# A change to a kernel

A Trainium2 kernel in raw Bass. Each change is traced through the code before it is run; then its result is given, and at the end why.

## The inputs

From the reference program:

~~~python
D_MODEL = 1024
BATCH = 1
SEQ = 512
DEPTH = 2
HEAD_DIM = 64
D_RNN = D_MODEL // 2
H_RNN = D_RNN // HEAD_DIM
RNN_BLOCK = D_RNN // H_RNN
CONV_W = 4
RG_C = 8.0
H_FOX = (D_MODEL // 2) // HEAD_DIM
FOX_W = H_FOX * HEAD_DIM
H_SB = D_MODEL // HEAD_DIM
SB_W = H_SB * HEAD_DIM
D_FF = 11 * D_MODEL // 4
Q_BLOCK = 128
RMS_EPS = 1e-6
N_EVEN = (DEPTH + 1) // 2
N_ODD = DEPTH // 2
HY_IN = 2 * D_RNN + 3 * FOX_W + H_FOX
HY_MIX = D_RNN + FOX_W
DEPTH_2 = 1
GRID_W = 64
CTX_LEN = 256
CHUNK = 128
RET_HEADS = 4
RET_DK = 128
RET_DV = 128
ML_HEADS = 4
ML_DH = 128
RET_W = RET_HEADS * RET_DK
RET_VW = RET_HEADS * RET_DV
ML_W = ML_HEADS * ML_DH
N_ML_GATES = 4 * ML_HEADS
FFN_HIDDEN = -((-8 * D_MODEL) // (3 * 256)) * 256
ROPE_BASE = 10000.0
EPS = 1e-6
IN_WIDTHS = (RET_W, RET_W, RET_VW, RET_VW, ML_W, ML_W, ML_W, ML_W, N_ML_GATES, D_MODEL, D_MODEL)
IN_COLS = sum(IN_WIDTHS)
_drawn_inputs = setup_inputs
def setup_inputs(seed=0):
    out = dict(first_inputs(seed))
    for name, value in second_inputs(seed + 1).items():
        if name != "x":
            out[name + "_2"] = value
    return out
def setup_inputs(seed=0):
    import zlib
    import numpy as np
    out = dict(_drawn_inputs(seed))
    spreads = {}
    factors = {'rg_gate_b': 8.0,
     'fox_qk_norm': 4.487,
     'b_ada_2': 2.796,
     'norm1_gain_2': 7.507,
     'norm2_gain_2': 8.0,
     'final_gain_2': 2.834}
    for name, (base, spread) in spreads.items():
        noise = np.random.default_rng([zlib.crc32(name.encode()), seed]).standard_normal(out[name].shape)
        drawn = base * np.exp(spread * noise) if base else spread * noise
        out[name] = __import__('jax').numpy.asarray(drawn.astype(out[name].dtype))
    for name, factor in factors.items():
        out[name] = (out[name] * factor).astype(out[name].dtype)
    return out
~~~

## The kernel

This version passes the check below. Parts that the changes do not touch are left out, as marked.

~~~python
from contextlib import ExitStack
import numpy as np
import concourse.bass as bass
from concourse import mybir
P = 128
D, S, SC = 1024, 512, 256
KT = D // P
FF = 2816
FT = FF // P
UNIT = 2048
UC = 256
FOXH, SBH, HD = 8, 16, 64
NH = 4
TB = S // P
# ... lines 15 to 27 left out
FFN_IN, FFN_OUT = 22, 12
FFN_UNITS = FFN_IN + FFN_OUT
FFN_CHUNKS = (8, 8, 6)
U_FFN = [0, 49, 83, 133, 209]
U_HY, U_HYO, U_SB, U_SBO, U_B2, U_B2O = 34, 45, 117, 129, 167, 205
N_UNITS = 243
class Tally:
    def __init__(self, sem):
        self.sem, self.n = sem, 0
    def up(self, k=1):
        self.n += k
        return self.sem, k
    def now(self):
# ... lines 41 to 50 stand in the diff
    ("rg", "feat", 2), ("mo", "feat", 2)) for i in range(k)]
V_CTX, V_RET, V_PREP, V_ML = 9, 15, 19, 22
UP_VISITS = [v for h in range(2) for v in [("feat", (n, i)) for n in ("br", "bm") for i in range(2)] + [("up", (n, h)) for n in ("ret", "ml")]]
# ... lines 54 to 57 left out
N_NORM = {"ffn0": 0, "mix0": 1, "ffn1": 2, "ffn2": 3, "mix1": 4, "ffn3": 5, "norm1": 6, "norm2": 7, "final": 8}
N_LATE = 6
FFN_NORM = ("ffn0", "ffn1", "ffn2", "ffn3", "norm2")
def build(nc, A):
    ctx = ExitStack()
    with ctx:
        def sb(name, shape, dt=F32):
# ... lines 65 to 70 left out
        PS = ctx.enter_context(nc.psum_tensor("PS", [P, 8, 512], F32))
        XT = sb("XT", [P, KT, S])
        HH, HL = sb("HH", [P, KT, S], F32R), sb("HL", [P, KT, S], F32R)
        RAW = [sb(f"RAW{s}", [P, UNIT]) for s in range(2)]
# ... lines 75 to 79 left out
        SQT, SSACC, RINV = sb("SQT", [P, 2, S]), sb("SSACC", [P, S]), sb("RINV", [P, S])
        HT = sb("HT", [P, 2, S])
        SPT = sb("SPT", [P, 8, 12])
# ... lines 83 to 85 left out
        RCOL = sb("RCOL", [P, TB])
# ... lines 87 to 92 left out
        GH, GL, ADAW, ACC = ff["GH"], ff["GL"], ff["ADAW"], ff["ACC"]
# ... lines 94 to 97 left out
        sbm = layout("sbm", [("Q", [P, 8, S], F32), ("K", [P, 8, S], F32), ("V", [P, TB, D], F32), ("E", [P, 2, 1280], F32),
                             ("SH", [P, 2, 1280], F32R), ("SL", [P, 2, 1280], F32R), ("W", [P, 2, 1280], F32), ("TRI", [P, P], F32R),
                             ("NONE", [P, P], F32R), ("MASK", [P, P], F32R), ("EYE", [P, P], F32R)])
# ... lines 101 to 103 left out
        sby = layout("sby", [("YH", [P, 8, S], F32R), ("YL", [P, 8, S], F32R)])
# ... lines 105 to 108 left out
        b2 = layout("b2", lead + [("ROPE", [P, 2, S], F32), ("SW", [P, 2, S], F32), ("HOLE", [P, 2 * KT, SC], F32), ("CT", [P, KT, SC], F32)])
# ... lines 110 to 125 left out
        raw_loaded = [sem(f"raw_loaded{s}") for s in range(2)]
        T = {n: Tally(sem(n)) for n in (
            "vec_in", "small_in", "x_upd", "const_in", "ada_in", "ada_step", "ada_mm", "ada_mod", "mod_ready", "small", "act_step", "dve_step", "pool_step",
# ... lines 129 to 135 stand in the diff
            "rt_e", "rt_x", "rt_m", "rt_qx", "rt_q", "rt_ce", "rt_ks", "rt_st", "rt_stc", "rt_s", "rt_sm", "rt_o", "rt_out",
# ... lines 137 to 140 left out
        T["cond_ready"] = Tally(sem("cond_ready"))
# ... lines 142 to 148 stand in the diff
        Y0 = {"hy": 0, "sb": 8, "b2": 16}
        OFF = {0: 0, 1: 512, 3: 896, 2: 1024}
        def zs(h):
            return PS[:, 3 * (h % 2):3 * (h % 2) + 3, :].rearrange("p b c -> p (b c)")
# ... lines 153 to 161 left out
        DSUM = mw["KS"][:, :, :, :].rearrange("p a b c -> p (a b c)")
# ... lines 163 to 168 stand in the diff
            if k < V_RET:
# ... lines 170 to 177 left out
        @block.sync
# ... lines 179 to 184 stand in the diff
                sp.dma_start(dst[:, :, 64:P], src[:, :, P:P + 64]).then_inc(raw_loaded[slot], 16)
# ... lines 186 to 197 stand in the diff
            u1 = U_B2 + len(B2_UNITS)
            with sp.Fori(0, (N_UNITS - u1) // 2) as i:
                for s in range(2):
                    sp.wait_ge(T["w_lo"].sem, 2 * i + (u1 + s - 1))
                    load((u1 + s) % 2, 2 * i + (u1 + s))
            for t in range(0, KT, 2):
                sp.wait_ge(T["ht_ready"].sem, 8 * (N_NORM["final"] - N_LATE) + t + 2)
                sp.dma_start(A["out"][:, t:t + 2, :], XT[:, t:t + 2, :]).then_inc(*T["out_stored"].up(16))
            sp.wait_ge(*T["out_stored"].now())
        @block.gpsimd
        def _(pool):
            def const(dst, src):
                pool.dma_start(dst, src).then_inc(*T["const_in"].up(16))
            def conditioning(f):
                def half(u, h):
                    pool.dma_start(ADAW[:, :], A["w_ada"][u, :, 1024 * h:1024 * h + 1024]).then_inc(*T["ada_in"].up(16))
# ... lines 214 to 225 left out
            pool.wait_ge(T["visit_done"].sem, U_HY)
# ... lines 227 to 231 left out
            pool.wait_ge(T["visit_done"].sem, U_FFN[1])
# ... lines 233 to 235 left out
            pool.wait_ge(T["visit_done"].sem, U_SB)
            for n, (name, src) in enumerate((("TRI", "c_tri"), ("NONE", "c_negones"), ("MASK", "c_strict"))):
                const(sbm["W"][:, 0, P * n:P * n + P], A[src])
            pool.wait_ge(T["visit_done"].sem, U_FFN[3] + 1)
            const(b2["CT"][:, :, :], A["ctx"])
            pool.wait_ge(T["visit_done"].sem, U_B2)
            const(b2["ROPE"][:, :, :], A["c_rope"])
            pool.wait_ge(T["rope_done"].sem, 8)
            pool.wait_ge(T["visit_done"].sem, U_B2 + V_RET)
# ... lines 245 to 250 left out
        def _(act):
            st, sm = T["act_step"], T["small"]
            def split_hi(slot, free):
                if free is not None:
                    act.wait_ge(T["visit_done"].sem, free)
                act.activation(WH[slot][:, :], RAW[slot][:, :], ACT.Copy).then_inc(*T["w_hi"].up())
            def split(u):
# ... lines 258 to 270 stand in the diff
                act.activation(dst, src, ACT.Ln, scale=1.0 / width, bias=EPSC[:, 0:1]).then_inc(*st.up())
                act.wait_ge(*st.now())
                return act.activation(dst, dst, ACT.Exp, scale=-0.5)
            def inverse(m):
                logs_table()
                act.wait_ge(T["ss_sum"].sem, m + 1)
                root_inverse(RINV[:, :], PS[:, 4, :], D).then_inc(*T["rms_ready"].up())
            def high_x(name, t):
                act.activation(HH[:, t, :], XT[:, t, :], ACT.Copy, scale=gain_of(name, t)).then_inc(*T["hh_ready"].up())
            def norm(m, shift=None):
                inverse(m)
                if m != N_NORM["final"]:
                    high_parts(m, shift, 0, KT)
# ... lines 284 to 291 left out
            def ffn(n, shift=None, lead=None, tail=None, aside=None):
                u0, v0, m_ = U_FFN[n], U_FFN[n], N_NORM[FFN_NORM[n]]
# ... lines 294 to 301 left out
                def pair(i, first):
# ... lines 303 to 310 left out
                    if not late:
                        act.wait_ge(T["visit_done"].sem, 2 * i + v0 + 1)
# ... lines 313 to 317 left out
                with act.Fori(1, FFN_IN // 2) as i:
                    pair(i, False)
# ... lines 320 to 330 stand in the diff
                    act.wait_ge(T["ss_acc"].sem, 4 * i + (8 * (r + 1) + 2 * j))
                    act.wait_ge(T["x_upd"].sem, 4 * i + (X0 + 8 * r + 2 * j + 2))
                    for m in range(2 * (then is not None)):
                        high_x(then, 4 * i + (2 * j + m))
                    for m in range(2):
                        act.activation(SQT[:, m, :], XT[:, 4 * i + 2 * j + m, :], ACT.Square).then_inc(*T["sq_ready"].up())
                if loop:
                    with act.Fori(0, 2) as i:
                        group(i, 0)
                        group(i, 1)
                else:
                    for i in range(2):
                        group(i, 0)
                        group(i, 1)
            def feat(dst, i, b, func=ACT.Copy, scale=1.0):
# ... lines 346 to 348 left out
            def tok(dst, i, b, blocks=TB, scale=1.0):
# ... lines 350 to 382 left out
                act.wait_ge(T["evac"].sem, 4 if t0 < 4 else 6)
# ... lines 384 to 386 left out
                        act.wait_ge(T["qk_ss"].sem, t - 1)
# ... lines 388 to 391 left out
                    act.wait_ge(T["qk_ss"].sem, t + 1)
                    if t >= 2:
                        act.wait_ge(T["qk_norm"].sem, t - 1)
# ... lines 395 to 398 left out
                act.wait_ge(T["evac"].sem, 7 + i)
# ... lines 400 to 432 left out
            act.wait_ge(T["f_abs"].sem, 1)
# ... lines 434 to 442 left out
            act.wait_ge(T["c_ready"].sem, 1)
# ... lines 444 to 476 left out
            def sb_logs(h):
                E = sbm["E"][:, h % 2, :]
                act.wait_ge(T["sb_z"].sem, h + 1)
                if h >= 2:
                    act.wait_ge(T["sb_sl"].sem, h - 1)
                act.activation(E, zs(h)[:, 0:1280], ACT.Abs).then_inc(*st.up())
                act.wait_ge(*st.now())
                act.activation(E, E, ACT.Exp, scale=-1.0).then_inc(*st.up())
                act.wait_ge(*st.now())
                act.activation(E, E, ACT.Ln, bias=1.0).then_inc(*T["sb_ln"].up())
            def sb_weights(h):
                act.wait_ge(T["sb_tri"].sem, h + 1)
# ... lines 489 to 517 stand in the diff
                for t in range(KT):
# ... lines 519 to 530 left out
                            act.wait_ge(T["visit_done"].sem, U_FFN[3] + FFN_IN + 10)
# ... lines 532 to 537 left out
            def take(k):
                (name, i), b = B2_VISITS[k][1], bank(k)
                act.wait_ge(T["visit_done"].sem, U_B2 + k + 1)
                if name in ("rq", "rk"):
                    scale = P ** -0.5 if name == "rk" else 1.0
# ... lines 543 to 681 left out
        def _(dve):
            st, sm = T["dve_step"], T["small"]
            def split_lo(slot, u):
                dve.wait_ge(T["w_hi"].sem, u + 1)
# ... lines 686 to 692 stand in the diff
                ins.then_inc(*st.up())
                dve.wait_ge(*st.now())
            def low_x(m, name, t):
                dve.wait_ge(T["hh_ready"].sem, t + (8 * m + 1))
                dve.scalar_tensor_tensor(HL[:, t, :], XT[:, t, :], gain_of(name, t), f32(HH[:, t, :]), ALU.mult, ALU.subtract)\
                    .then_inc(*T["h_ready"].up())
            def norm(m, gain, shift=None):
                dve.wait_ge(T["rms_ready"].sem, m + 1)
                final = m == N_NORM["final"]
                def scaled(kt):
                    dst = XT[:, kt, :] if final else HT[:, kt % 2, :]
# ... lines 704 to 713 left out
                def tiles(k0, k1):
# ... lines 715 to 721 left out
                return tiles
            def sum_square(count, slot):
                dve.wait_ge(T["sq_ready"].sem, count + 1)
                dve.wait_ge(T["ss_acc"].sem, count)
# ... lines 726 to 732 stand in the diff
                    last = dve.tensor_scalar(dst[:, t0 + t, UC * i:UC * i + UC], PS[:, b + t // 2, UC * (t % 2):UC * (t % 2) + UC],
                                             RCOL[:, t0 + t:t0 + t + 1], None, ALU.mult)
                return last
# ... lines 736 to 753 left out
            def ffn(n, gain=None, shift=None, scale=0.5, lead=None, tail=None, aside=None):
                u0, m_ = U_FFN[n], N_NORM[FFN_NORM[n]]
# ... lines 756 to 760 left out
                        dve.wait_ge(T["rms_ready"].sem, m_ + 1)
                    if not first or n:
                        dve.wait_ge(T["g_mul"].sem, 2 * i + 22 * n)
                    dve.wait_ge(T["visit_done"].sem, 2 * i + (u0 + 1))
# ... lines 765 to 772 left out
                            dve.wait_ge(T["visit_done"].sem, 2 * i + u0 + 2)
# ... lines 774 to 804 left out
                with dve.Fori(ADA_PER, FFN_IN // 2) as i:
                    pair(i, False, False)
# ... lines 807 to 826 stand in the diff
                    dve.wait_ge(st.sem, cleared)
                    for m in range(2):
                        sum_square(4 * i + (8 * (r + 1) + 2 * j + m), m)
                if loop:
                    with dve.Fori(0, 2) as i:
                        group(i, 0)
                        group(i, 1)
                else:
                    for i in range(2):
                        group(i, 0)
                        group(i, 1)
# ... lines 838 to 841 left out
            a, e, u, l, d, t, la, sp = (SPT[:, k, :] for k in range(8))
# ... lines 843 to 869 left out
                step(dve.tensor_scalar(QKG[:, 0:1], col("qk", 0), HD ** -0.5, None, ALU.mult))
                step(dve.tensor_copy(QKG[:, 1:2], col("qk", 1)))
                dve.tensor_copy(col("ml_b", 1, rows=100)[64:100, :], col("ml_b", 1, rows=36)).then_inc(*T["mlb_in"].up())
            ffn(0, lead=start_sums)
            XC, R, I, UP = hy["XC"], hy["R"], hy["I"], hy["UP"]
# ... lines 875 to 898 left out
                dve.wait_ge(T["qk_rms"].sem, t + 1)
                dve.scalar_tensor_tensor(dst, dst, QKG[:, t // 4:t // 4 + 1], HT[:, t % 2, :], ALU.mult, ALU.mult).then_inc(*T["qk_norm"].up())
            def take(k):
                (name, i), b = HY_VISITS[k][1], hy_bank(k)
                dve.wait_ge(T["visit_done"].sem, U_HY + k + 1)
# ... lines 904 to 913 left out
            dve.wait_ge(T["rms_ready"].sem, N_NORM["mix0"] + 1)
# ... lines 915 to 919 left out
            dve.wait_ge(T["evac"].sem, 2)
# ... lines 921 to 959 left out
            dve.wait_ge(T["evac"].sem, 9)
            step(dve.tensor_scalar(F0, F0, col("fox_b", rows=8), None, ALU.add))
            dve.scalar_tensor_tensor(F1, F0, -1.0, F0, ALU.mult, ALU.max).then_inc(*T["f_abs"].up())
# ... lines 963 to 968 left out
            dve.wait_ge(T["f_ln"].sem, 1)
            step(dve.scalar_tensor_tensor(F0, F0, 0.0, F1, ALU.min, ALU.subtract))
            dve.tensor_tensor_scan(C[0:8, :], F2, F0, 0.0, ALU.mult, ALU.add).then_inc(*T["c_ready"].up())
            take(10)
            dve.wait_ge(T["c_hi"].sem, 1)
            dve.tensor_tensor(hy["CH"][:, 1, :], C, f32(hy["CH"][:, 0, :]), ALU.subtract).then_inc(*T["c_lo"].up())
            for m in range(4):
                dve.wait_ge(T["y_hi"].sem, m + 1)
                dve.tensor_tensor(HY_YL[m], XC[:, m, :], f32(HY_YH[m]), ALU.subtract).then_inc(*T["y_ready"].up())
# ... lines 978 to 990 left out
            def out_low(y, hi, lo, src):
                dve.wait_ge(T["y_hi"].sem, y)
                dve.tensor_tensor(lo, src, f32(hi), ALU.subtract).then_inc(*T["y_ready"].up())
# ... lines 994 to 1005 left out
            for k, (g, lo, j) in enumerate((("norm1", 8, 0), ("norm1", 8, 1), ("norm2", 32, 0))):
                ins = dve.scalar_tensor_tensor(CSC[:, k, :], MOD[:, lo:lo + 8, j], 1.0, col(g, 0, 8), ALU.add, ALU.mult)
                if k < 2:
# ... lines 1009 to 1058 stand in the diff
                    dve.wait_ge(T["csq"].sem, t_ + 1)
# ... lines 1060 to 1091 left out
                            dve.wait_ge(T["evac"].sem, ev(k))
# ... lines 1093 to 1099 left out
            dve.wait_ge(T["evac"].sem, ev(V_RET - 1))
# ... lines 1101 to 1217 left out
            dve.wait_ge(T["evac"].sem, ev(V_UP - 1))
# ... lines 1219 to 1235 left out
                        dve.wait_ge(T["y_hi"].sem, 16 + t + 1)
                        y = b2["RQ" if t < 4 else "MQ"][:, t % 4, :]
                        dve.tensor_tensor(po["YL"][:, t, :], y, f32(po["YH"][:, t, :]), ALU.subtract).then_inc(*T["y_ready"].up())
# ... lines 1239 to 1244 left out
                dve.wait_ge(T["evac"].sem, ev(k + 3))
# ... lines 1246 to 1249 left out
                    dve.wait_ge(T["visit_done"].sem, U_B2 + k + 5)
                    dve.tensor_tensor(HT[:, m % 2, :], PS[:, 4 + m, :], po["BG"][:, m, :], ALU.mult).then_inc(*T["up_c"].up())
                def products_ml(m):
                    dve.wait_ge(T["visit_done"].sem, U_B2 + k + 6)
# ... lines 1254 to 1279 left out
        def _(pe):
# ... lines 1281 to 1286 left out
            def feature_major(slot, xh, xl, banks, tokens=S, k0=0, n=KT, start=True, stop=True, width=UC, ready=None, by=None, m0=0,
                              w0=0):
                wh, wl = (w[slot][:, :].rearrange("p (k c) -> p k c", c=width) for w in (WH, WL))
                for k in range(n):
                    if ready is not None:
                        pe.wait_ge(by or T["h_ready"].sem, ready + k + 1)
                    for m, b in enumerate(banks):
                        c = slice(P * (m0 + m), P * (m0 + m) + P)
                        last = three(PS[:, b, 0:tokens], wh[:, w0 + k, c], wl[:, w0 + k, c], tile(xh, k0 + k, tokens), tile(xl, k0 + k, tokens),
                                     start and k == 0, stop and k == n - 1)
                return last
            def token_major(slot, xh, xl, b, blocks, t0=0):
                wh, wl = (w[slot][:, :].rearrange("p (k c) -> p k c", c=UC) for w in (WH, WL))
                for t in range(blocks):
                    out = PS[:, b + t // 2, UC * (t % 2):UC * (t % 2) + UC]
                    c = slice(P * (t0 + t), P * (t0 + t) + P)
                    for k in range(KT):
                        last = three(out, xh[:, k, c], xl[:, k, c], wh[:, k, :], wl[:, k, :], k == 0, k == KT - 1)
                return last
            def norm(m):
                pe.wait_ge(T["ss_acc"].sem, 8 * (m + 1))
                pe.matmul(PS[:, 4, :], ONES[:, :], SSACC[:, :], start=True, stop=True).then_inc(*T["ss_sum"].up())
            def rms_columns(b):
                for t in range(TB):
                    last = pe.matmul(PS[:, b, t:t + 1], RINV[:, P * t:P * t + P], IDENT[:, 0:1], start=True, stop=True)
                last.then_inc(*T["rcol_mm"].up())
            def ffn(n, aside=None):
                m = N_NORM[FFN_NORM[n]]
                u0, late = U_FFN[n], m < N_LATE
# ... lines 1316 to 1327 left out
                def pair(i, first, carry):
                    for s, banks in ((0, (0, 1)), (1, (2, 3))):
                        pe.wait_ge(T["w_lo"].sem, 2 * i + (u0 + s + 1))
                        if not first:
                            pe.wait_ge(T["g_mul" if s else "a_ready" if late else "silu_ready"].sem, 2 * i + 22 * n)
                        feature_major((u0 + s) % 2, HH, HL, banks, ready=8 * m if first and s == 0 else None)\
                            .then_inc(*T["visit_done"].up())
# ... lines 1335 to 1339 left out
                with pe.Fori(1, ADA_PER) as i:
# ... lines 1341 to 1348 stand in the diff
                        pe.wait_ge(T["w_lo"].sem, 2 * len(chunks) * i + (u + 1))
                        if g0 is not None:
# ... lines 1351 to 1357 stand in the diff
                            aside(len(chunks) * (2 * i + j) + c)
                if loop:
                    with pe.Fori(0, 2) as i:
# ... lines 1361 to 1369 stand in the diff
                    last = feature_major(u % 2, HH, HL, (b,) if kind == "gates" else (b, b + 1), ready=ready)
                elif kind == "cgates":
                    last = feature_major(u % 2, hc["HCH"], hc["HCL"], (b,), tokens=SC)
                elif kind == "tok":
                    last = token_major(u % 2, HH, HL, b, TB)
                else:
                    last = token_major(u % 2, hc["HCH"], hc["HCL"], b, 2)
                last.then_inc(*T["visit_done"].up())
# ... lines 1378 to 1381 left out
                    pe.wait_ge(T["evac"].sem, EV["hy"] + k - 1)
# ... lines 1383 to 1391 left out
                    pe.wait_ge(T["qk_sq"].sem, t + 1)
                    if t >= 2:
                        pe.wait_ge(T["qk_rms"].sem, t - 1)
# ... lines 1395 to 1397 left out
                    pe.wait_ge(T["rms_ready"].sem, N_NORM["mix0"] + 1)
# ... lines 1399 to 1416 left out
            pe.wait_ge(T["evac"].sem, EV["sb"])
# ... lines 1418 to 1429 left out
            def values(out_bank, h, v, probs, widths):
                r = slice(64 * (h % 2), 64 * (h % 2) + 64)
                for j in range(TB):
                    last = pe.matmul(PS[r, out_bank, P * j:S], v[:, j, HD * h:HD * h + HD], probs(j), start=j == 0, stop=True,
                                     skip_group_check=True)
                return last
            pe.wait_ge(T["qk_norm"].sem, 8)
            pe.wait_ge(T["c_lo"].sem, 1)
            pe.wait_ge(T["fx_const"].sem, 1)
            fox_scores(0)
            for h in range(FOXH):
# ... lines 1441 to 1451 left out
                if h >= 4 and h % 2 == 0:
                    pe.wait_ge(T["y_ready"].sem, 4 + h // 2 - 1)
                values(6 + h // 2 % 2, h, hy["V"], lambda j: hy["PT"][:, h % 2, j, 0:S - P * j], None).then_inc(*T["fx_o"].up())
            pe.wait_ge(T["y_ready"].sem, 8)
# ... lines 1456 to 1494 stand in the diff
                    for j in range(i, TB):
                        w = S - P * j
                        o = OFF[i] + P * (j - i)
                        for part in ("SH", "SL"):
# ... lines 1499 to 1526 stand in the diff
                    pe.matmul(PS[:, 0, 0:SC], ONES[:, :], SSC, start=True, stop=True).then_inc(*T["css_sum"].up())
            ffn(3, context)
# ... lines 1529 to 1537 left out
                    pe.wait_ge(T["rms_ready"].sem, N_NORM["norm1"] + 1)
                elif k >= 4:
                    pe.wait_ge(T["evac"].sem, ev(k - 4 if k < V_RET else k - 1 if V_ML <= k < V_UP else k - 2))
# ... lines 1541 to 1545 left out
            pe.wait_ge(T["evac"].sem, ev(V_RET - 1))
# ... lines 1547 to 1626 left out
                    pe.wait_ge(T["evac"].sem, ev(v - (1 if v >= V_ML else 2)))
                    pe.wait_ge(T["w_lo"].sem, u + 1)
# ... lines 1629 to 1633 left out
            pe.wait_ge(T["evac"].sem, ev(V_ML - 1))
# ... lines 1635 to 1665 left out
                pe.wait_ge(T["evac"].sem, ev(V_UP + 6 * i + 3))
                for s in range(2):
                    u = U_B2 + V_UP + 6 * i + 4 + s
                    pe.wait_ge(T["w_lo"].sem, u + 1)
                    pe.wait_ge(T["y_ready"].sem, 20 + 4 * s)
# ... lines 1671 to 1677 left out
            residual(RES["b2"], U_B2O, (8,), po["MH"], po["ML"], False, tiles=T["m_ready"].sem)
# ... lines 1679 to 1733 left out
    hy, b2, out = g["hy_w_in"][0], g["w_in_2"][0], {}
    out["w_ada"] = np.stack(_columns(g["w_ada_2"][0], 0, 6 * D))
    ffn = [_ffn_units(g["ffn_w_in"][l, k], g["ffn_w_out"][l, k]) for l in range(2) for k in range(2)]
# ... lines 1737 to 1790 left out
    arrays, A = {}, {}
    for name, a in _pack(inputs).items():
        arrays["in_" + name] = a
        A[name] = nc.dram_tensor("in_" + name, a.shape, F32, kind="ExternalInput").ap()
# ... lines 1795 to 1798 left out
~~~

## The check

Each version is built for the chip and then run in the instruction-level simulator with its race detector on. The run must end, and the outputs must be finite and agree with the reference within bounds. A version can fail by a data race, a semaphore race, a deadlock, NaN or inf, wrong values, a read of memory that it has not written, or a refusal by the build. The simulator fills memory that was never written with NaN and refuses most reads of bytes that still belong to an earlier tile.

## Change 1, to the kernel above

~~~diff
--- before.py
+++ after.py
@@ -41,10 +41,23 @@
         return self.sem, self.n
 HY_VISITS = ([("feat", (n, i)) for n in ("u", "q", "k", "gate") for i in range(2)] + [("gates", ("f", 0))]
              + [("tok", ("v", i)) for i in range(2)])
-SB_VISITS = [(kind, (n, i)) for i in range(4) for n, kind in (("q", "feat"), ("k", "feat"), ("v", "tok"))]
-def sb_halves(h):
-    v = 3 * (h // 4) + 3
-    return [[(v, 0), (v, 1)], [(v + 1, 0)], [(v + 1, 1), (v + 2, 0)], [(v + 2, 1)]][h % 4] if v < len(SB_VISITS) else []
+SB_LOADS = [("qk", 0), ("v", 0), ("qk", 1), ("qk", 2), ("v", 1), ("qk", 3), ("qk", 4), ("v", 2), ("qk", 5), ("qk", 6), ("v", 3), ("qk", 7)]
+SB_STEPS = [step for q in range(8) for step in (("q", q), ("k", q), ("v", q))]
+SB_AHEAD = [[3], [4, 5], [6], [7, 8], [9], [10, 11], [12], [13]]
+def sb_slot(k):
+    return int(SB_LOADS[k][0] == "qk") if k < len(SB_LOADS) else (k + 1) % 2
+def sb_before(k):
+    return max([j + 1 for j in range(min(k, len(SB_LOADS))) if sb_slot(j) == sb_slot(k)], default=k - 1)
+def sb_load_of(n):
+    kind, q = SB_STEPS[n]
+    return SB_LOADS.index(("v", q // 2) if kind == "v" else ("qk", q))
+def sb_ends(n):
+    kind, q = SB_STEPS[n]
+    return kind == "k" or kind == "v" and q % 2 == 1
+def sb_done(k):
+    return sum(sb_ends(n) for n in range(1 + max(n for n in range(len(SB_STEPS)) if sb_load_of(n) == k)))
+def sb_bank(n):
+    return {0: 0, 1: 1, 4: 6}.get(n, 7)
 B2_VISITS = [(kind, (n, i)) for n, kind, k in (
     ("crk", "ctok", 2), ("crv", "ctok", 2), ("cmk", "ctok", 2), ("cmv", "ctok", 2), ("cmg", "cgates", 1),
     ("rk", "feat", 2), ("rq", "feat", 2), ("rv", "tok", 2), ("mg", "gates", 1), ("mk", "feat", 2), ("mv", "tok", 2), ("mq", "feat", 2),
@@ -129,7 +142,7 @@
             "w_hi", "w_lo", "visit_done", "evac", "sq_ready", "ss_acc", "ss_sum", "rms_ready", "ht_ready", "hh_ready",
             "h_ready", "rcol_mm", "rcol_ready", "a_ready", "silu_ready", "g_scaled", "g_mul", "gelu_ready", "gh_ready", "g_ready", "out_stored",
             "xc_ready", "rg_mm", "rg_sig", "rg_at", "rg_b2", "rg_sq", "y_f32", "y_hi", "y_ready", "up_clear",
-            "qk_sq", "qk_ss", "qk_rms", "qk_norm", "f_abs", "f_ln", "c_ready", "c_hi", "c_lo", "fx_const", "sb_const", "sb_sl", "sb_half", "sb_half_out",
+            "qk_sq", "qk_ss", "qk_rms", "qk_norm", "f_abs", "f_ln", "c_ready", "c_hi", "c_lo", "fx_const", "sb_const", "sb_sl", "sb_half", "sb_taken", "qk_in",
             "fx_s", "fx_max", "fx_exp", "fx_p", "fx_t", "fx_pt", "fx_o",
             "sb_z", "sb_ln", "sb_tri", "sb_exp", "sb_o",
             "csq", "css_acc", "css_sum", "crms", "cht", "chh", "ch_ready", "rope_sw", "rope_done",
@@ -142,7 +155,7 @@
         block = ctx.enter_context(nc.Block())
         V0 = {"hy": U_HY, "sb": U_SB, "b2": U_B2}
         EV = {"hy": 0, "sb": len(HY_VISITS)}
-        EV["b2"] = EV["sb"] + len(SB_VISITS)
+        EV["b2"] = EV["sb"]
         def ev(k):
             return EV["b2"] + 1 + k - sum(kind == "up" for kind, _ in B2_VISITS[:k])
         RES = {"ffn0": 0, "hy": 1, "ffn1": 2, "ffn2": 3, "sb": 4, "ffn3": 5, "b2": 6, "ffn4": 7}
@@ -163,6 +176,12 @@
         WM = (ml["W0"], ml["W1"])
         def C0N(k):
             return ml["C0"][:, k // 2, 256 * (k % 2):256 * (k % 2) + 256]
+        def raw_need(u):
+            return 16 * (u // 2 + 1) + (32 if u % 2 else -32) * (u >= U_SBO)
+        def sb_raw(k):
+            return 16 * ((U_SB + sb_slot(k)) // 2 + sum(sb_slot(j) == sb_slot(k) for j in range(k + 1)))
+        def out_bank(r, g, m):
+            return (7, 0, 4, 5, 6, 7, 4, 5)[2 * g + m] if r == 4 else 4 + 2 * (g % 2) + m
         def hy_bank(k):
             return 2 * k if k < 4 else 4 + 2 * (k % 2)
         def bank(k):
@@ -179,6 +198,12 @@
         def _(sp):
             def load(slot, unit):
                 sp.dma_start(RAW[slot][:, :], A["weights"][unit]).then_inc(raw_loaded[slot], 16)
+            def load_pair(slot, unit, half):
+                dst = RAW[slot][:, :].rearrange("p (k c) -> p k c", c=UC)
+                for m in range(2):
+                    src = A["weights"][unit + m].rearrange("p (k c) -> p k c", c=UC)
+                    sp.dma_start(dst[:, :, P * m:P * m + P], src[:, :, P * half:P * half + P])\
+                        .then_inc(*(T["qk_in"].up(16) if m == 0 else (raw_loaded[slot], 16)))
             def load_gates(slot, unit):
                 dst, src = (t.rearrange("p (k c) -> p k c", c=UC) for t in (RAW[slot][:, :], A["weights"][unit]))
                 sp.dma_start(dst[:, :, 0:64], src[:, :, 0:64]).then_inc(*T["gates_in"].up(16))
@@ -186,12 +211,26 @@
             sp.dma_start(XT[:, :, :], A["x"]).then_inc(*T["x_upd"].up(16))
             load(0, 0)
             load(1, 1)
-            with sp.Fori(0, (U_B2 - 3) // 2) as i:
+            with sp.Fori(0, (U_SB - 3) // 2) as i:
                 for s in range(2):
                     sp.wait_ge(T["w_lo"].sem, 2 * i + s + 1)
                     load(s, 2 * i + s + 2)
-            sp.wait_ge(T["w_lo"].sem, U_B2 - 2)
-            load((U_B2 - 1) % 2, U_B2 - 1)
+            sp.wait_ge(T["w_lo"].sem, U_SB - 2)
+            load((U_SB - 1) % 2, U_SB - 1)
+            for k, (kind, q) in enumerate(SB_LOADS):
+                before = sb_before(k)
+                sp.wait_ge(T["w_lo"].sem, U_SB + before if before > 0 else U_SB - 1 + k)
+                if kind == "v":
+                    load(0, U_SB + 3 * q + 2)
+                else:
+                    load_pair(1, U_SB + 3 * (q // 2), q % 2)
+            for u in (U_SBO, U_SBO + 1):
+                sp.wait_ge(T["w_lo"].sem, U_SBO)
+                load(u % 2, u)
+            with sp.Fori(0, (U_B2 - U_SBO - 2) // 2) as i:
+                for s in range(2):
+                    sp.wait_ge(T["w_lo"].sem, 2 * i + (U_SBO + s + 1))
+                    load((U_SBO + s) % 2, 2 * i + (U_SBO + s + 2))
             for k, unit in enumerate(B2_UNITS):
                 sp.wait_ge(T["w_lo"].sem, U_B2 + k - 1)
                 (load_gates if "gates" in B2_VISITS[k][0] else load)((U_B2 + k) % 2, U_B2 + unit)
@@ -258,13 +297,26 @@
                 if u < N_UNITS:
                     if u in GATE_UNITS:
                         act.wait_ge(T["gates_in"].sem, 16 * GATE_UNITS.index(u) + 16)
-                    act.wait_ge(raw_loaded[u % 2], 16 * (u // 2 + 1))
+                    if U_SB <= u < U_SBO:
+                        sb_split(u - U_SB)
+                        return
+                    act.wait_ge(raw_loaded[u % 2], raw_need(u))
                     split_hi(u % 2, u - 1 if u >= 2 else None)
+            def sb_split(k):
+                kind, q = SB_LOADS[k]
+                if kind == "qk":
+                    act.wait_ge(T["qk_in"].sem, 16 * q + 16)
+                act.wait_ge(raw_loaded[sb_slot(k)], sb_raw(k))
+                before = sb_before(k)
+                split_hi(sb_slot(k), U_SB + sb_done(before - 1) if before > 0 else U_SB - 1 + k)
             def split_at(base, per, i, off):
                 u = base + off
+                if isinstance(i, int):
+                    split(u + per * i)
+                    return
                 free = per * i + (base + off - 1)
-                act.wait_ge(raw_loaded[u % 2], per * 8 * i + 16 * (u // 2 + 1))
-                split_hi(u % 2, free if not isinstance(free, int) or free > 0 else None)
+                act.wait_ge(raw_loaded[u % 2], per * 8 * i + raw_need(u))
+                split_hi(u % 2, free)
             def logs_table():
                 act.preload_act_table_set("natural_log_exp_and_others")
             def root_inverse(dst, src, width):
@@ -320,11 +372,11 @@
                 high_g(FFN_IN // 2 - 1)
                 if tail:
                     tail()
-                residual(RES[f"ffn{n}"], u0 + FFN_IN, 3, n < 3, ("mix0", "ffn2", "mix1", None, None)[n], aside)
-            def residual(r, u0, chunks, loop, then=None, aside=None):
+                residual(RES[f"ffn{n}"], u0 + FFN_IN, 3, n < 2, ("mix0", "ffn2", "mix1", None, None)[n], aside)
+            def residual(r, u0, chunks, loop, then=None, aside=None, ahead=0):
                 def group(i, j):
                     for c in range(chunks):
-                        if not (isinstance(i, int) and u0 + chunks * (2 * i + j) + c + 1 >= N_UNITS):
+                        if not isinstance(i, int) or ahead < u0 + chunks * (2 * i + j) + c + 1 < N_UNITS:
                             split_at(u0, 2 * chunks, i, chunks * j + c + 1)
                         if aside:
                             aside(chunks * (2 * i + j) + c)
@@ -489,29 +541,26 @@
                 if h == 0:
                     act.wait_ge(*T["sb_const"].now())
                 if h >= 2:
-                    act.wait_ge(T["sb_o"].sem, h - 1)
+                    act.wait_ge(T["sb_o"].sem, h // 2)
                 act.activation(sbm["W"][:, h % 2, :], zs(h)[:, 0:1280], ACT.Exp).then_inc(*T["sb_exp"].up())
-            def sb_out(h):
-                if h % 2:
-                    act.wait_ge(T["sb_o"].sem, h + 1)
-                    act.activation(sby["YH"][:, h // 2, :], PS[:, 6, :], ACT.Copy).then_inc(*T["y_hi"].up())
-            split(U_SB + 1)
+            def sb_out(q):
+                act.wait_ge(T["sb_o"].sem, q + 1)
+                act.activation(sby["YH"][:, q, :], PS[:, 6, :], ACT.Copy).then_inc(*T["y_hi"].up())
+            sb_split(1)
             inverse(N_NORM["mix1"])
-            split(U_SB + 2)
-            split(U_SB + 3)
+            sb_split(2)
             logs_table()
-            sb_logs(0)
-            for h in range(SBH):
-                if h + 1 < SBH:
-                    sb_logs(h + 1)
-                sb_weights(h)
-                for k, s in sb_halves(h):
-                    if s == 0:
-                        split(U_SB + k + 1)
-                if h >= 1:
-                    sb_out(h - 1)
-            sb_out(SBH - 1)
-            residual(RES["sb"], U_SBO, 1, True, "ffn3")
+            for q in range(SBH // 2):
+                sb_logs(2 * q)
+                sb_logs(2 * q + 1)
+                if q:
+                    sb_out(q - 1)
+                for k in SB_AHEAD[q]:
+                    split(U_SB + k)
+                sb_weights(2 * q)
+                sb_weights(2 * q + 1)
+            sb_out(SBH // 2 - 1)
+            residual(RES["sb"], U_SBO, 1, False, "ffn3", ahead=U_SBO + 1)
             def context_squares():
                 act.wait_ge(T["const_in"].sem, 16 * 8)
                 act.wait_ge(T["g_ready"].sem, 22 * 4)
@@ -686,7 +735,7 @@
                 dve.tensor_tensor(WL[slot][:, :], RAW[slot][:, :], f32(WH[slot][:, :]), ALU.subtract).then_inc(*T["w_lo"].up())
             def split(u):
                 if u < N_UNITS:
-                    split_lo(u % 2, u)
+                    split_lo(sb_slot(u - U_SB) if U_SB <= u < U_SBO else u % 2, u)
             def split_at(base, per, i, off):
                 split_lo((base + off) % 2, per * i + (base + off))
             def step(ins):
@@ -726,7 +775,7 @@
                 dve.tensor_tensor(SSACC[:, :], SSACC[:, :], SQT[:, slot, :], ALU.add).then_inc(*T["ss_acc"].up())
             def rms_columns():
                 dve.wait_ge(T["rcol_mm"].sem, T["rcol_ready"].n + 1)
-                dve.tensor_copy(RCOL[:, :], PS[:, 2 if T["rcol_ready"].n == 0 else 7, 0:TB]).then_inc(*T["rcol_ready"].up())
+                dve.tensor_copy(RCOL[:, :], PS[:, 2 if T["rcol_ready"].n == 0 else 5, 0:TB]).then_inc(*T["rcol_ready"].up())
                 dve.wait_ge(*T["rcol_ready"].now())
             def over_rms(dst, i, b, t0, blocks):
                 for t in range(blocks):
@@ -807,20 +856,20 @@
                 gated(FFN_IN // 2 - 1)
                 if tail:
                     tail()
-                residual(RES[f"ffn{n}"], u0 + FFN_IN, 3, n < 3, scale, ("mix0", "ffn2", "mix1", None, None)[n], aside)
-            def residual(r, u0, chunks, loop, scale, then=None, aside=None):
+                residual(RES[f"ffn{n}"], u0 + FFN_IN, 3, n < 2, scale, ("mix0", "ffn2", "mix1", None, None)[n], aside)
+            def residual(r, u0, chunks, loop, scale, then=None, aside=None, ahead=0):
                 dve.memset(SSACC[:, :], 0.0).then_inc(*st.up())
                 cleared = st.n
                 def group(i, j):
                     for c in range(chunks):
-                        if not (isinstance(i, int) and u0 + chunks * (2 * i + j) + c + 1 >= N_UNITS):
+                        if not isinstance(i, int) or ahead < u0 + chunks * (2 * i + j) + c + 1 < N_UNITS:
                             split_at(u0, 2 * chunks, i, chunks * j + c + 1)
                         if aside:
                             aside(chunks * (2 * i + j) + c)
                     dve.wait_ge(T["visit_done"].sem, 2 * chunks * i + (u0 + chunks * (j + 1)))
                     for m in range(2):
                         t = 4 * i + 2 * j + m
-                        dve.scalar_tensor_tensor(XT[:, t, :], PS[:, 4 + 2 * j + m, :], scale if isinstance(scale, float) else scale(t),
+                        dve.scalar_tensor_tensor(XT[:, t, :], PS[:, out_bank(r, 2 * i + j if isinstance(i, int) else j, m), :], scale if isinstance(scale, float) else scale(t),
                                                  XT[:, t, :], ALU.mult, ALU.add).then_inc(*T["x_upd"].up())
                     for m in range(2 * (then is not None)):
                         low_x(N_NORM[then], then, 4 * i + (2 * j + m))
@@ -1009,50 +1058,53 @@
                     step(ins)
             ins.then_inc(*T["mod_ready"].up())
             dve.wait_ge(*T["mod_ready"].now())
-            def take_half(k, s, b=None):
-                name, i = SB_VISITS[k][1]
-                if s or b is not None:
-                    dve.wait_ge(T["visit_done"].sem, U_SB + k + 1)
+            def take_step(n):
+                (kind, q), b = SB_STEPS[n], sb_bank(n)
+                if sb_ends(n):
+                    dve.wait_ge(T["visit_done"].sem, U_SB + sum(sb_ends(j) for j in range(n + 1)))
                 else:
-                    dve.wait_ge(T["sb_half"].sem, k - 2)
-                if name == "v":
-                    last = over_rms(sbm["V"], i, 7 if b is None else b, 2 * s, 2)
+                    dve.wait_ge(T["sb_half"].sem, sum(not sb_ends(j) for j in range(n + 1)))
+                if kind == "v":
+                    last = over_rms(sbm["V"], q // 2, b, 2 * (q % 2), 2)
                 else:
-                    last = dve.scalar_tensor_tensor(sbm[name.upper()][:, 2 * i + s, :], PS[:, 7 if b is None else b, :],
-                                                    HD ** -0.5 if name == "q" else 1.0, RINV[:, :], ALU.mult, ALU.mult)
-                if s:
-                    last.then_inc(*T["evac"].up())
-                elif b is None:
-                    last.then_inc(*T["sb_half_out"].up())
-            for k in range(3):
-                split(U_SB + k + 1)
-                if k == 0:
-                    dve.wait_ge(T["rms_ready"].sem, N_NORM["mix1"] + 1)
-                if k == 2:
-                    rms_columns()
-                take_half(k, 0, 2 * k)
-                take_half(k, 1, 2 * k + 1)
-            def sb_soft(h):
+                    last = dve.scalar_tensor_tensor(sbm[kind.upper()][:, q, :], PS[:, b, :], HD ** -0.5 if kind == "q" else 1.0, RINV[:, :],
+                                                    ALU.mult, ALU.mult)
+                last.then_inc(*T["sb_taken"].up())
+            split(U_SB + 1)
+            dve.wait_ge(T["rms_ready"].sem, N_NORM["mix1"] + 1)
+            take_step(0)
+            take_step(1)
+            rms_columns()
+            split(U_SB + 2)
+            take_step(2)
+            def sb_soft(h, between=None):
                 E = sbm["E"][:, h % 2, :]
                 dve.wait_ge(T["sb_ln"].sem, h + 1)
                 if h >= 2:
                     dve.wait_ge(T["sb_tri"].sem, h - 1)
                 step(dve.scalar_tensor_tensor(E, zs(h)[:, 0:1280], 0.0, E, ALU.max, ALU.add))
                 step(dve.tensor_copy(sbm["SH"][:, h % 2, :], E))
+                if between is not None:
+                    take_step(between)
                 dve.tensor_tensor(sbm["SL"][:, h % 2, :], E, f32(sbm["SH"][:, h % 2, :]), ALU.subtract).then_inc(*T["sb_sl"].up())
-            def sb_low(h):
-                if h % 2:
-                    out_low(9 + h // 2, sby["YH"][:, h // 2, :], sby["YL"][:, h // 2, :], PS[:, 6, :])
-            for h in range(SBH):
-                sb_soft(h)
-                for k, s in sb_halves(h):
-                    take_half(k, s)
-                    if s == 0:
-                        split(U_SB + k + 1)
-                if h >= 1:
-                    sb_low(h - 1)
-            sb_low(SBH - 1)
-            residual(RES["sb"], U_SBO, 1, True, 1.0, "ffn3")
+            def sb_low(q):
+                out_low(9 + q, sby["YH"][:, q, :], sby["YL"][:, q, :], PS[:, 6, :])
+            for q in range(SBH // 2):
+                ahead = [U_SB + k for k in SB_AHEAD[q]]
+                n = 3 * q + 3 if q + 1 < SBH // 2 else None
+                sb_soft(2 * q, n)
+                sb_soft(2 * q + 1)
+                if q:
+                    sb_low(q - 1)
+                for u in ahead[:-1]:
+                    split(u)
+                if n:
+                    take_step(n + 1)
+                split(ahead[-1])
+                if n:
+                    take_step(n + 2)
+            sb_low(SBH // 2 - 1)
+            residual(RES["sb"], U_SBO, 1, False, 1.0, "ffn3", ahead=U_SBO + 1)
             def context_squares():
                 step(dve.memset(SSC, 0.0))
                 for t_ in range(KT):
@@ -1341,8 +1393,8 @@
                     pair(i, False, carries)
                 with pe.Fori(ADA_PER, FFN_IN // 2) as i:
                     pair(i, False, False)
-                residual(RES[f"ffn{n}"], u0 + FFN_IN, FFN_CHUNKS, GH, GL, n < 3, 22 * n, aside=aside)
-            def residual(r, u0, chunks, xh, xl, loop, g0=None, tiles=None, aside=None):
+                residual(RES[f"ffn{n}"], u0 + FFN_IN, FFN_CHUNKS, GH, GL, n < 2, 22 * n, aside=aside)
+            def residual(r, u0, chunks, xh, xl, loop, g0=None, tiles=None, aside=None, g_from=0):
                 def group(i, j):
                     for c, n in enumerate(chunks):
                         u = u0 + len(chunks) * j + c
@@ -1351,7 +1403,7 @@
                             pe.wait_ge(T["g_ready"].sem, g0 + sum(chunks[:c + 1]))
                         if c == 0:
                             pe.wait_ge(T["x_upd"].sem, 4 * i + (X0 + 8 * r + 2 * j - 2))
-                        feature_major(u % 2, xh, xl, (4 + 2 * j, 5 + 2 * j), k0=sum(chunks[:c]), n=n, start=c == 0,
+                        feature_major(u % 2, xh, xl, [out_bank(r, 2 * i + j if isinstance(i, int) else j, m) for m in range(2)], k0=sum(chunks[:c]), n=n, start=c == 0,
                                       ready=0 if tiles is not None and u == u0 and isinstance(i, int) and i == 0 else None, by=tiles,
                                       stop=c == len(chunks) - 1).then_inc(*T["visit_done"].up())
                         if aside:
@@ -1361,9 +1413,8 @@
                         group(i, 0)
                         group(i, 1)
                 else:
-                    for i in range(2):
-                        group(i, 0)
-                        group(i, 1)
+                    for g in range(g_from, 4):
+                        group(g // 2, g % 2)
             def project(u, kind, b, ready=None):
                 pe.wait_ge(T["w_lo"].sem, u + 1)
                 if kind in ("feat", "gates"):
@@ -1456,39 +1507,31 @@
             residual(RES["hy"], U_HYO, (8,), HY_YH, HY_YL, True)
             ffn(1)
             ffn(2)
-            for k in range(3):
-                if k == 2:
-                    pe.wait_ge(T["rms_ready"].sem, N_NORM["mix1"] + 1)
-                    rms_columns(7)
-                project(U_SB + k, SB_VISITS[k][0], 2 * k, 8 * N_NORM["mix1"] if k == 0 else None)
-                if k == 0:
-                    norm(N_NORM["mix1"])
-            pe.wait_ge(T["rcol_ready"].sem, 2)
-            pe.wait_ge(T["sb_const"].sem, 1)
-            def half(k, s):
-                u = U_SB + k
-                if s == 0:
-                    pe.wait_ge(T["w_lo"].sem, u + 1)
-                    pe.wait_ge(T["evac"].sem, EV["sb"] + k)
+            def proj(n):
+                (kind, q), k, b = SB_STEPS[n], sb_load_of(n), sb_bank(n)
+                first = kind == "q" or kind == "v" and q % 2 == 0
+                if first:
+                    pe.wait_ge(T["w_lo"].sem, U_SB + k + 1)
+                if n >= 3:
+                    pe.wait_ge(T["sb_taken"].sem, n if b == 7 else n - 1)
+                if kind == "v":
+                    last = token_major(sb_slot(k), HH, HL, b, 2, t0=2 * (q % 2))
                 else:
-                    pe.wait_ge(T["sb_half_out"].sem, k - 2)
-                if SB_VISITS[k][0] == "feat":
-                    last = feature_major(u % 2, HH, HL, (7,), m0=s)
-                else:
-                    last = token_major(u % 2, HH, HL, 7, 2, t0=2 * s)
-                last.then_inc(*T["visit_done" if s else "sb_half"].up())
-            def sb_scores(h):
-                r = slice(64 * (h % 2), 64 * (h % 2) + 64)
-                if h % 4 == 0:
-                    pe.wait_ge(T["evac"].sem, EV["sb"] + 3 * (h // 4) + (2 if h else 3))
-                if h >= 2:
-                    pe.wait_ge(T["sb_exp"].sem, h - 1)
+                    last = feature_major(sb_slot(k), HH, HL, (b,), m0=int(kind == "k"), ready=8 * N_NORM["mix1"] if n == 0 else None)
+                last.then_inc(*T["visit_done" if sb_ends(n) else "sb_half"].up())
+            def sb_scores(q):
+                pe.wait_ge(T["sb_taken"].sem, 3 * q + 2)
+                if q:
+                    pe.wait_ge(T["sb_exp"].sem, 2 * q)
                 for i in (0, 1, 3, 2):
-                    last = pe.matmul(zs(h)[:, OFF[i]:OFF[i] + S - P * i], sbm["K"][r, h // 2, P * i:P * i + P], sbm["Q"][r, h // 2, P * i:S],
-                                     start=i != 3, stop=True, skip_group_check=True)
-                for i in range(TB):
-                    last = pe.matmul(zs(h)[:, OFF[i]:OFF[i] + P], sbm["EYE"][:, :], sbm["MASK"][:, :], start=False, stop=True, skip_group_check=True)
-                last.then_inc(*T["sb_z"].up())
+                    for h in (2 * q, 2 * q + 1):
+                        r = slice(64 * (h % 2), 64 * (h % 2) + 64)
+                        pe.matmul(zs(h)[:, OFF[i]:OFF[i] + S - P * i], sbm["K"][r, q, P * i:P * i + P], sbm["Q"][r, q, P * i:S],
+                                  start=i != 3, stop=True, skip_group_check=True)
+                for h in (2 * q, 2 * q + 1):
+                    for i in range(TB):
+                        last = pe.matmul(zs(h)[:, OFF[i]:OFF[i] + P], sbm["EYE"][:, :], sbm["MASK"][:, :], start=False, stop=True, skip_group_check=True)
+                    last.then_inc(*T["sb_z"].up())
             def sb_logs(h):
                 pe.wait_ge(T["sb_sl"].sem, h + 1)
                 for i in range(TB):
@@ -1499,28 +1542,54 @@
                             last = pe.matmul(zs(h)[:, o:o + w], sbm["TRI" if i == j else "NONE"][:, :], sbm[part][:, h % 2, OFF[j]:OFF[j] + w],
                                              start=False, stop=True, skip_group_check=True)
                 last.then_inc(*T["sb_tri"].up())
-            def sb_values(h):
-                pe.wait_ge(T["sb_exp"].sem, h + 1)
-                if h % 4 == 0:
-                    pe.wait_ge(T["evac"].sem, EV["sb"] + 3 * (h // 4) + 3)
-                if h >= 2 and h % 2 == 0:
-                    pe.wait_ge(T["y_ready"].sem, 8 + h // 2)
-                values(6, h, sbm["V"], lambda j: sbm["W"][:, h % 2, OFF[j]:OFF[j] + S - P * j], None).then_inc(*T["sb_o"].up())
-            sb_scores(0)
-            for h in range(SBH):
-                halves = sb_halves(h)
-                if h + 1 < SBH:
-                    sb_scores(h + 1)
-                for k, s in halves[:1]:
-                    half(k, s)
-                sb_logs(h)
-                for k, s in halves[1:]:
-                    half(k, s)
-                if h >= 1:
-                    sb_values(h - 1)
-            sb_values(SBH - 1)
-            pe.wait_ge(T["y_ready"].sem, 16)
-            residual(RES["sb"], U_SBO, (8,), sby["YH"], sby["YL"], True)
+            def sb_values(q):
+                pe.wait_ge(T["sb_exp"].sem, 2 * q + 2)
+                pe.wait_ge(T["sb_taken"].sem, 6 * (q // 2) + 6)
+                if q:
+                    pe.wait_ge(T["y_ready"].sem, 8 + q)
+                for j in range(TB):
+                    for h in (2 * q, 2 * q + 1):
+                        last = pe.matmul(PS[64 * (h % 2):64 * (h % 2) + 64, 6, P * j:S], sbm["V"][:, j, HD * h:HD * h + HD],
+                                         sbm["W"][:, h % 2, OFF[j]:OFF[j] + S - P * j], start=j == 0, stop=True, skip_group_check=True)
+                last.then_inc(*T["sb_o"].up())
+            def first_out(m, k0, k1):
+                pe.wait_ge(T["y_ready"].sem, 8 + k1)
+                return feature_major(U_SBO % 2, sby["YH"], sby["YL"], (out_bank(RES["sb"], 0, m),), k0=k0, n=k1 - k0, w0=k0, m0=m,
+                                     start=k0 == 0, stop=k1 == KT)
+            proj(0)
+            norm(N_NORM["mix1"])
+            proj(1)
+            pe.wait_ge(T["rms_ready"].sem, N_NORM["mix1"] + 1)
+            rms_columns(5)
+            proj(2)
+            pe.wait_ge(T["rcol_ready"].sem, 2)
+            pe.wait_ge(T["sb_const"].sem, 1)
+            for q in range(SBH // 2):
+                tail = q + 1 == SBH // 2
+                sb_scores(q)
+                if tail:
+                    pe.wait_ge(T["w_lo"].sem, U_SBO + 1)
+                    pe.wait_ge(T["sb_taken"].sem, 24)
+                    first_out(0, 0, 3)
+                else:
+                    proj(3 * q + 3)
+                if q:
+                    sb_values(q - 1)
+                if tail:
+                    first_out(0, 3, 6)
+                else:
+                    proj(3 * q + 4)
+                sb_logs(2 * q)
+                sb_logs(2 * q + 1)
+                if not tail:
+                    proj(3 * q + 5)
+            pe.wait_ge(T["sb_exp"].sem, SBH - 1)
+            first_out(1, 0, 7)
+            sb_values(SBH // 2 - 1)
+            first_out(0, 6, 7)
+            first_out(0, 7, 8)
+            first_out(1, 7, 8).then_inc(*T["visit_done"].up())
+            residual(RES["sb"], U_SBO, (8,), sby["YH"], sby["YL"], False, g_from=1)
             def context(c):
                 if c == 0:
                     pe.wait_ge(T["css_acc"].sem, 8)
~~~

### Trace

1. Hunks in diff order.
- Tables: `SB_VISITS` and `sb_halves` go; `SB_LOADS` (12 loads), `SB_STEPS` (24 steps), `SB_AHEAD`, `sb_slot`, `sb_before`, `sb_load_of`, `sb_ends`, `sb_done` and `sb_bank` come.
- Semaphores: `sb_half_out` goes; `sb_taken` and `qk_in` come. `EV["b2"]` becomes `EV["sb"]`.
- Helpers: `raw_need`, `sb_raw` and `out_bank`.
- SP: `load_pair` fills one RAW slot from two units; the stream is cut at U_SB and U_SBO.
- ACT: `split`, `sb_split`, `split_at`, the ffn residual now unrolled for n = 2 too, and the sb loop by head pairs.
- DVE: slot choice, `rms_columns` bank 7 to 5, `out_bank`, `take_step` and the pair loop.
- PE: unrolled residual, `proj`, paired scores and values, `first_out`, and the residual from group 1.

2. Tables by hand. Loads 0..11 are qk0, v0, qk1, qk2, v1, qk3, qk4, v2, qk5, qk6, v3, qk7. Slots are 1 for qk and 0 for v. For k = 12, `(k + 1) % 2` is 1 and 129 % 2 is 1; for k = 13 it is 0 and 130 % 2 is 0. The slots therefore join the numbering of U_SBO correctly.
`sb_before` gives -1, 0, 1, 3, 2, 4, 6, 5, 7, 9, 8, 10, then 12 and 11 for k = 12 and 13. Each is one more than the previous load of the same slot.

3. Does SP overwrite a RAW slot that is still being split? `sp.Fori(0, (U_SB - 3) // 2)` has 57 trips and loads units 2 to 115. Then `w_lo >= 115` precedes unit 116 into slot 0.
Load 0 has before = -1, so it waits for `U_SB - 1 + k` = 116: units 0..115 are split and slot 1 is free. Load 1 waits for 117, so unit 116 is split and slot 0 is free. Load 2 waits for 118, which is load 0's split. Load 3 waits for 120, a middle one such as load 7 waits for 122, and load 11 waits for 127. These waits protect the buffers.

4. How many increments has each `raw_loaded` had at load 0? Unit loads give one increment of 16 each to slot u % 2. Slot 0 has had units 0, 2, ..., 116, which is 59 loads, or 944. Slot 1 has had 1, 3, ..., 115, which is 58 loads, or 928.
`load_pair` sends its m = 0 DMA to `qk_in` and only m = 1 to `raw_loaded[slot]`, so a pair adds 16. `load_gates` also gives `raw_loaded` one 16, as the printed tail of it shows. After load 0 lands, slot 1 stands at 944.

5. Who consumes load 0? In ACT's ffn(2), `n < 2` is false, so the residual runs with integer i. The base u0 is 83 + 22 = 105. The last group (i = 1, j = 1, c = 2) calls `split_at(105, 6, 1, 6)`; u is 111, and `split(u + per * i)` is split(117). `U_SB <= u < U_SBO` holds, so `sb_split(0)` runs. It first waits for `qk_in` at 16, which the m = 0 DMA gives.

6. Next is `act.wait_ge(raw_loaded[sb_slot(k)], sb_raw(k))`, with `return 16 * ((U_SB + sb_slot(k)) // 2 + sum(...))`. For k = 0 the slot is 1, (117 + 1) // 2 is 59, and the sum over j in range(1) is 1. The threshold is 16 * 60 = 960. Step 4 found 944. Is the count in step 4 off by one?

7. Cross-check against the old rule and the new one. The passing code waited `16 * (u // 2 + 1)`, which for u = 117 is 16 * 59 = 944, agreeing with step 4. `raw_need(129)` is 16 * 65 + 32 = 1072, or 67 loads: 58 + 8 qk + unit 129 = 67. `raw_need(130)` is 16 * 66 - 32 = 1024, or 64 loads: 59 + 4 v + unit 130 = 64. Both agree with bases 58 for slot 1 and 59 for slot 0.
`sb_raw` uses 59 for slot 1 and 58 for slot 0, so the two bases are exchanged.

8. Can any other increment lift slot 1 to 960? The next DMA into slot 1 is load 2, behind `sp.wait_ge(w_lo, 118)`. SP can issue load 1 first, but that goes to `raw_loaded[0]`. `w_lo` reaches 118 only through DVE's `split_lo(1, 117)`, whose first line is `dve.wait_ge(T["w_hi"].sem, u + 1)`, that is 118. `w_hi` 118 is the increment of the very activation in `split_hi` that stands behind ACT's wait for 960.
The cycle is ACT on raw_loaded1 >= 960, SP on w_lo >= 118, DVE on w_hi >= 118. No timing lets it open. PE then waits in `proj(0)` for `w_lo >= 118`.

9. The slot 0 side: load 1 would want 16 * (58 + 1) = 944, already reached by unit 116. ACT could read `RAW[0]` while v0's DMA is still writing it, a data race. But `sb_split(1)` stands after `sb_split(0)` on ACT, and DVE's split of 118 follows its split of 117, so neither read is reached.

10. Does anything fail before the stall? ffn(2)'s residual has r = 3, so `out_bank` gives `4 + 2 * (g % 2) + m`: banks 4, 5, 6, 7, 4, 5, 6, 7, the same as before. The unrolled `split_at` for units 106 to 116 uses `raw_need(u)` with no added term, for example 16 * 59 for 116, which is met. The free count passed is u - 1, as before. Loops for n = 0 and 1 keep the per * 8 * i stride: per = 6 gives 48 per trip, three loads per slot.

11. Remaining places, briefly. PE's `proj` waits `sb_taken` n for bank 7, which is one full step behind, and bank 6 (n = 4) waits 3 before `sb_values(0)` uses it. `rms_columns(5)` writes bank 5 where DVE reads 5. Head pairs use disjoint banks 0..2 and 3..5. `first_out(0, ...)` uses bank 7 after `sb_taken` 24, and `first_out(1, ...)` uses bank 0 after `sb_exp` 15. `load_pair` copies 8 x 128 columns per half, within RAW. No builder refusal shows; operand kinds are the old ones.

12. Weighing. The stall at load 0 is certain on every schedule, and it comes before the possible early read of `RAW[0]` in step 9. No earlier wrong access was found through ffn(2). The forecast is that ACT, SP and DVE wait on each other for ever at the start of the sb phase, through the exchanged bases in `sb_raw`.

Verdict before the run: it deadlocks (chance of passing: 2 in 100).

### Result

The version deadlocked.

~~~text
DeadlockException: Deadlock detected!
simulate(): machine quiescent with 10 timeline(s) still parked — deadlock:
  Core 0: ACT waits for SP, SP waits for DVE, DVE waits for ACT.
  The program has branches, so an instruction said to be still to come may never run.
  Core 0: ACT is stuck at I-1338 (EventSemaphore, just before kernel.py:295): raw_loaded1 (Sem101) is 944 and must be >= 960. SP I-91 (DMACopy, kernel.py:205) would add 16, but comes 1 instruction after I-90, where SP is stuck; 17 more instructions would add to it.
  Core 0: SP is stuck at I-90 (DMACopy, kernel.py:205): w_lo (Sem116) is 117 and must be >= 118. DVE I-4166 (TensorTensor, kernel.py:735) would add 1, but DVE is stuck at it; 93 more instructions would add to it.
  Core 0: DVE is stuck at I-4166 (TensorTensor, kernel.py:735): w_hi (Sem115) is 117 and must be >= 118. ACT I-1339 (Activation, kernel.py:295) would add 1, but comes 1 instruction after I-1338, where ACT is stuck; 89 more instructions would add to it.
  Core 0: PL is stuck at I-335 (DMACopy, kernel.py:249): visit_done (Sem117) is 117 and must be >= 134. PE I-9250 (Matmult, kernel.py:1336) would add 1, but comes 49 instructions after I-9193, where PE is stuck; 93 mor
~~~

## Trying a fix

Step 7 found this fault, and the message bears it out: `raw_loaded1` stands at 944 against the 960 of `sb_raw(0)`. The base per slot must be 59 loads for slot 0 and 58 for slot 1, which `(U_SB + 1 - sb_slot(k)) // 2` gives.

~~~diff
--- before.py
+++ after.py
@@ -180,5 +180,5 @@
             return 16 * (u // 2 + 1) + (32 if u % 2 else -32) * (u >= U_SBO)
         def sb_raw(k):
-            return 16 * ((U_SB + sb_slot(k)) // 2 + sum(sb_slot(j) == sb_slot(k) for j in range(k + 1)))
+            return 16 * ((U_SB + 1 - sb_slot(k)) // 2 + sum(sb_slot(j) == sb_slot(k) for j in range(k + 1)))
         def out_bank(r, g, m):
             return (7, 0, 4, 5, 6, 7, 4, 5)[2 * g + m] if r == 4 else 4 + 2 * (g % 2) + m
~~~

Load 0 now waits for 944 on slot 1 and load 1 for 960 on slot 0, so neither a stall nor an early read remains. Load 11 asks 16 * 66 = 1056, and `raw_need(129)` follows at 1072. The risk is the pair loop behind the stall, which has not run yet. Its counts close by hand: 12 visits, 24 steps taken, and banks 7 and 0 free before `first_out`. Overlaps in left-out layouts stay unchecked. Chance of passing: 82 in 100.

The patched version passed the check.

The pass confirms both thresholds: slot 1's wait can now be met, and slot 0's wait counts the load it needs. It also shows the pair loop, `first_out` and the residual from group 1 running through for these inputs, though not the worth of each hunk alone. The patch cures the fault, adds no order beyond what each load needs and gives up nothing; the same line serves every sb load of both slots (not run on a chip).

## Why change 1 failed

The deciding rule is arithmetic from the code: a threshold must be no lower than the increments up to and including the load it stands for, unless something else orders that load before its reader, and no increment it needs may depend on the wait. Before the change every load alternated slots, so `16 * (u // 2 + 1)` was exact. A chip would be harmed too: the Trainium skill's page on debugging hangs names an unsatisfiable set of semaphore waits as a usual cause of a hang (not run on a chip).

The trace in hindsight. The forecast was right. Steps 6 to 8 decided it, and they hold: the message confirms the threshold and the cycle, and the repair, which changes only that line, confirms the exchanged bases. Step 9 named a second fault, the slot 0 threshold one load too low. It was never reached, so the failing run does not settle it; the patched version does not have it, because load 1 there waits for 960. The closures in step 11 on `proj`, `rms_columns(5)`, the head pairs and `first_out` cover code after the stall: the failing run leaves them open, and the pass of the patched version agrees with them.

To carry over. When a change replaces a regular alternating load stream with one whose slot order differs, count by hand the increments each slot's semaphore holds at the seam and compare them with the first threshold in each slot, using the real parity of the starting unit.
